# A change to a kernel

A Trainium2 kernel in raw Bass. Each change is traced through the code before it is run; then its result is given, and at the end why.

## The inputs

From the reference program:

~~~python
D_MODEL = 1024
BATCH = 1
SEQ = 1024
DEPTH = 2
DEC_BATCH = 1
DEC_SEQ = 32
PAST_LEN = 2048
CHUNK = 64
A_HEADS = 4
A_HEAD_DIM = 64
A_WIDTH = A_HEADS * A_HEAD_DIM
A_CHUNK = 128
B_HEADS = 8
B_KV_HEADS = 2
HEAD_DIM = 64
B_WIDTH = B_HEADS * HEAD_DIM
B_KV_WIDTH = B_KV_HEADS * HEAD_DIM
IDX_HEADS = 4
IDX_DIM = 64
TOPK_MAX = 256
Q_BLOCK = 128
ROPE_THETA = 10000.0
C_GROUPS = 4
C_WIDTH = 256
CONV_WIDTH = 31
MIX_WIDTH = A_WIDTH + B_WIDTH + C_WIDTH
D_FF = -(-(8 * D_MODEL) // (3 * 256)) * 256
N_MOD = 6
EPS = 1e-6
IN_SIZES = (2 * A_WIDTH, B_WIDTH, B_KV_WIDTH, B_KV_WIDTH, IDX_HEADS * IDX_DIM, IDX_DIM, IDX_HEADS, 2 * C_WIDTH)
N_IN = 2 * A_WIDTH + B_WIDTH + 2 * B_KV_WIDTH + IDX_HEADS * IDX_DIM + IDX_DIM + IDX_HEADS + 2 * C_WIDTH
kernel_name = 'hybrid_streaming_encoder_step'
_drawn_inputs = setup_inputs
def setup_inputs(seed: int = 0) -> dict:
    key = jax.random.key(seed)
    kk = jax.random.split(key, 26)
    nrm = lambda k, shape, s: jax.random.normal(k, shape, jnp.float32) * s
    return {
        'x_prompt': nrm(kk[0], (BATCH, SEQ, D_MODEL), 1.0),
        'x_sample': nrm(kk[1], (DEC_BATCH, DEC_SEQ, D_MODEL), 1.0),
        'cache_k': nrm(kk[2], (DEPTH, DEC_BATCH, PAST_LEN, B_KV_HEADS, HEAD_DIM), 1.0),
        'cache_v': nrm(kk[3], (DEPTH, DEC_BATCH, PAST_LEN, B_KV_HEADS, HEAD_DIM), 1.0),
        'cache_kidx': nrm(kk[4], (DEPTH, DEC_BATCH, PAST_LEN, IDX_DIM), 1.0),
        'state_conv': nrm(kk[5], (DEPTH, DEC_BATCH, CONV_WIDTH - 1, C_WIDTH), 0.5),
        'c_prompt': nrm(kk[6], (BATCH, D_MODEL), 1.0),
        'c_sample': nrm(kk[7], (DEC_BATCH, D_MODEL), 1.0),
        'w_ada': nrm(kk[8], (DEPTH, D_MODEL, N_MOD * D_MODEL), 0.5 * D_MODEL ** -0.5),
        'b_ada': nrm(kk[9], (DEPTH, N_MOD * D_MODEL), 0.01),
        'g_norm1': 1.0 + nrm(kk[10], (DEPTH, D_MODEL), 0.01),
        'g_norm2': 1.0 + nrm(kk[11], (DEPTH, D_MODEL), 0.01),
        'w_in': nrm(kk[12], (DEPTH, D_MODEL, N_IN), D_MODEL ** -0.5),
        'w_spatial': nrm(kk[13], (DEPTH, A_HEADS, A_CHUNK, A_CHUNK), A_CHUNK ** -0.5),
        'b_spatial': 1.0 + nrm(kk[14], (DEPTH, A_HEADS, A_CHUNK), 0.1),
        'w_dw': nrm(kk[15], (DEPTH, CONV_WIDTH, C_WIDTH), CONV_WIDTH ** -0.5),
        'b_dw': nrm(kk[16], (DEPTH, C_WIDTH), 0.01),
        'g_cnorm': 1.0 + nrm(kk[17], (DEPTH, C_WIDTH), 0.01),
        'w_out': nrm(kk[18], (DEPTH, MIX_WIDTH, D_MODEL), MIX_WIDTH ** -0.5),
        'w_gate': nrm(kk[19], (DEPTH, D_MODEL, D_FF), D_MODEL ** -0.5),
        'w_up': nrm(kk[20], (DEPTH, D_MODEL, D_FF), D_MODEL ** -0.5),
        'w_down': nrm(kk[21], (DEPTH, D_FF, D_MODEL), D_FF ** -0.5),
        'g_final': 1.0 + nrm(kk[22], (D_MODEL,), 0.01),
    }
def setup_inputs(seed=0):
    import zlib
    import numpy as np
    out = dict(_drawn_inputs(seed))
    spreads = {}
    factors = {'b_ada': 3.325,
     'g_norm1': 4.915,
     'g_norm2': 8.0,
     'b_spatial': 3.802,
     'b_dw': 8.0,
     'g_cnorm': 8.0,
     'g_final': 5.646}
    for name, (base, spread) in spreads.items():
        noise = np.random.default_rng([zlib.crc32(name.encode()), seed]).standard_normal(out[name].shape)
        drawn = base * np.exp(spread * noise) if base else spread * noise
        out[name] = __import__('jax').numpy.asarray(drawn.astype(out[name].dtype))
    for name, factor in factors.items():
        out[name] = (out[name] * factor).astype(out[name].dtype)
    return out
~~~

## The kernel

This version passes the check below. Parts that the changes do not touch are left out, as marked.

~~~python
from contextlib import ExitStack
import numpy as np
import concourse.bass as bass
from concourse import mybir
ALU = mybir.AluOpType
ACT = mybir.ActivationFunctionType
AX = mybir.AxisListType
F32 = mybir.dt.float32
F32R = mybir.dt.float32r
BF16 = mybir.dt.bfloat16
U32 = mybir.dt.uint32
P = 128
D = 1024
KD = D // P
SEQ, DEC, PAST = 1024, 32, 2048
TOK = SEQ + DEC
NT, TW = 3, TOK // 3
DEPTH = 2
HD = 64
QB = SEQ // P
FF = 22
GROUPS = (6, 5, 6, 5)
# ... lines 23 to 25 left out
CB = 32
HPB = 1 + SEQ // CB + 2
HPW = HPB * CB
# ... lines 29 to 32 left out
SEARCHED = list(range(2, QB))
WIDTHS = [(i + 1) * P for i in SEARCHED] + [SAMPLE_KEYS]
SC_AT = [sum(WIDTHS[:n]) for n in range(len(WIDTHS) + 1)]
NSRCH = len(WIDTHS)
BITS = 31
PAIRS_IN = {4: (0, 7), 5: (7, 14), 6: (14, 20)}
# ... lines 39 to 42 left out
ST_GATE, ST_SAMPLED, ST_CONV = 0, 2, 3
# ... lines 44 to 60 left out
OUT_STRIPS = 8
ROTATED = [S_KIW, S_QI0, S_QI1, S_K, S_Q0, S_Q1, S_Q2, S_Q3]
COPIED = [S_CA0, S_CG0, S_CA1, S_CG1, S_AV0, S_AV1, S_AU0, S_AU1, S_V]
FIRST_OUT = IN_STRIPS
FIRST_FF = FIRST_OUT + OUT_STRIPS
STRIPS = FIRST_FF + 2 * FF + len(GROUPS) * KD
# ... lines 67 to 73 left out
V_G1, V_G2, V_BADA, V_BDW, V_GCN, V_BS = 0, 8, 16, 64, 128, 130
V_COLS = 386
# ... lines 76 to 82 stand in the diff
        self.sem, self.per_layer, self.first = sem, per_layer, first
    def at(self, l, n):
        assert not isinstance(n, int) or isinstance(l, int) or n + self.first > 0
        return l * self.per_layer + (n + self.first)
def build(nc, a, o):
    a, o = dict(a), dict(o)
    with ExitStack() as ctx:
        def signal(name, per_layer, first=0):
            return Signal(ctx.enter_context(nc.semaphore(name)), per_layer, first)
        base = nc.sbuf_base + (-nc.sbuf_base) % 64
        end = nc.sbuf_usable_end
        def place(name, off, shape, dt):
            size = int(np.prod(shape[1:])) * (2 if dt == BF16 else 4)
            assert base + off + size <= end, (name, base + off + size - end)
            return nc.alloc_sbuf_tensor_at(name, shape, dt, offset=base + off)
        X_O = 0
        H_O = X_O + KD * TILE
        RING_O = H_O + 2 * KD * TILE
        R_O = RING_O + 5 * 4096
# ... lines 102 to 119 left out
        w_ada0 = [place(f"w_ada0_{s}", o, [P, 4, D], F32) for s, o in enumerate((H_O, H_O + 16384, R_O, R_O + 16384))]
# ... lines 121 to 127 left out
        assert CW_O + CONV_SLOTS * 4096 <= R_O + 6 * TILE
        ada_row = [place(f"ada_row{s}", R_O + 8 * TILE + s * 2048, [2, 4 * P], F32) for s in range(2)]
        qi = place("qi", R_O + 6 * TILE, [P, 2, TOK], F32)
        ki = place("ki", R_O + 8 * TILE, [P, TOK], F32)
        notsel = place("notsel", R_O + 6 * TILE, [P, SC_AT[-1]], BF16)
        SC_O = R_O + 9 * TILE
        score = place("score", SC_O, [P, SC_AT[-1]], F32)
        kcache = place("kcache", SC_O, [P, PAST], F32)
        vcache = place("vcache", SC_O + PAST * 4, [P, PAST // P, 2, P], F32)
        Z_O = SC_O + SC_AT[-1] * 4
        swapped = place("swapped", Z_O, [P, TOK], F32)
        wiT = place("wiT", Z_O + ZB, [P, TOK], F32)
        co = place("co", Z_O + ZB, [P, SEQ // CB + 1, CB], F32)
        st_tmp = place("st_tmp", Z_O + ZB, [P, TOK], F32)
        rank = place("rank", Z_O, [P, SEQ], F32)
        rank_samp = place("rank_samp", SC_O, [P, SAMPLE_KEYS], F32)
        CS_O = Z_O + 2 * ZB
# ... lines 145 to 151 stand in the diff
        sumsq = place("sumsq", H_O + (KD + 7) * TILE, [P, TOK], F32)
        rstd = place("rstd", R_O + 3 * TILE, [P, TOK], F32)
        xn = [place(f"xn{s}", R_O + (4 + s) * TILE, [P, TOK], F32) for s in range(2)]
        hf = [place(f"hf{s}", R_O + (6 + s) * TILE, [P, TOK], F32) for s in range(2)]
        m_hi = place("m_hi", R_O, [P, KD, TOK], F32R)
        m_lo = place("m_lo", R_O + KD * TILE, [P, KD, TOK], F32R)
        a_hi = place("a_hi", R_O, [P, GROUPS[0], TOK], F32R)
        a_lo = place("a_lo", R_O + GROUPS[0] * TILE, [P, GROUPS[0], TOK], F32R)
        silu = place("silu", R_O + 2 * GROUPS[0] * TILE, [P, TOK], F32)
        act_f = place("act_f", R_O + (2 * GROUPS[0] + 1) * TILE, [P, TOK], F32)
        at = [CS_O + 2 * TILE]
        def small(name, shape, dt):
            t = place(name, at[0], shape, dt)
# ... lines 165 to 171 stand in the diff
        qi_samp = small("qi_samp", [P, 2 * DEC], F32)
        ones_r = small("ones_r", [P, P], F32R)
        neg_ident = small("neg_ident", [P, 4, P], BF16)
        neg_fold = small("neg_fold", [DEC, 4, DEC], BF16)
        notsel_diag = small("notsel_diag", [P, P], BF16)
        fold = small("fold", [P, DEC], F32)
        wsel = small("wsel", [P, DEC], F32)
        wcol = small("wcol", [P, 1], F32)
        wi = small("wi", [P, QB + 1, 4], F32)
        cond_in = small("cond_in", [P, KD, 2], F32)
        cond = small("cond", [P, KD, 2], F32)
        mod_raw = small("mod_raw", [P, 2, 48], F32)
# ... lines 184 to 189 stand in the diff
        relu = probs
        s_sgn = small("s_sgn", [P, NSRCH], F32)
        s_rank = small("s_rank", [P, NSRCH], F32)
        s_need = small("s_need", [P, NSRCH], F32)
        s_thr = small("s_thr", [P, NSRCH], U32)
        s_cand = small("s_cand", [P, NSRCH], U32)
        s_cnt = small("s_cnt", [P, NSRCH], F32)
# ... lines 197 to 203 stand in the diff
        mean_w = con[:, C_MEAN:C_MEAN + P]
        def tiles3(bank):
# ... lines 206 to 208 left out
        def stat_parts(s):
            if s == ST_SAMPLED:
                return [(src[:, :, SEQ:TOK], st_tmp[:, at:at + 2 * DEC].rearrange("p (a b) -> p a b", a=2),
                         ps[:, 6, at:at + 2 * DEC].rearrange("p (a b) -> p a b", a=2)) for src, at in ((gv, 0), (cy, 2 * DEC))]
            src = gv[:, s - ST_GATE, 0:SEQ] if s < ST_SAMPLED else cy[:, s - ST_CONV, 0:SEQ]
            return [(src.rearrange("p (a b) -> p a b", a=2), st_tmp[:, 0:SEQ].rearrange("p (a b) -> p a b", a=2), ps[:, 6:8, :])]
        DMA = 16
        const_loaded = signal("const_loaded", 0)
        x_loaded = signal("x_loaded", 0)
        consts_made = signal("consts_made", 0)
        cond_ready = signal("cond_ready", 0)
        vec_loaded = signal("vec_loaded", DMA)
        rot_loaded = signal("rot_loaded", DMA)
        wsp_loaded = signal("wsp_loaded", DMA)
# ... lines 223 to 236 stand in the diff
        rms_summed = signal("rms_summed", 2)
        rstd_ready = signal("rstd_ready", 2)
# ... lines 239 to 241 left out
        w_loaded = signal("w_loaded", STRIPS * DMA)
        w_hi_ready = signal("w_hi_ready", STRIPS)
        w_ready = signal("w_ready", STRIPS, 1)
        w_used = signal("w_used", STRIPS, 2)
# ... lines 246 to 253 left out
        ki_twice = signal("ki_twice", DMA)
        ki_stored = signal("ki_stored", DMA)
# ... lines 256 to 307 left out
        silu_ready = signal("silu_ready", FF, 1)
        act_ready = signal("act_ready", FF, 1)
        a_hi_ready = signal("a_hi_ready", FF)
        a_ready = signal("a_ready", FF)
        x_fed = signal("x_fed", len(GROUPS) * KD, 1)
# ... lines 313 to 315 left out
        G_STRIP = [FIRST_FF + 2 * sum(GROUPS[:g]) + g * KD for g in range(len(GROUPS))]
# ... lines 317 to 319 left out
        DOTS = [(n, i, c, min(512, (i + 1) * P - c), hp) for n, i in enumerate(SEARCHED)
# ... lines 321 to 323 left out
        def settle(eng):
            eng.sem_inc(carried.sem, 1)
# ... lines 326 to 328 left out
        def _(sp):
            sp.dma_start(con[:], a["consts"]).then_inc(const_loaded.sem, 16)
# ... lines 331 to 342 stand in the diff
                    settle(sp)
                    sp.dma_start(w_raw[:, 0:nk, :], src).then_inc(w_loaded.sem, 16)
                def load_ada(m, slot):
                    sp.wait_ge(ada_used.sem, ada_used.at(l, m - 1))
                    settle(sp)
                    sp.dma_start(w_ada[slot][:], a["w_ada"][l, m]).then_inc(ada_loaded[slot].sem, 16)
                load_strip(0, a["w_in"][l, 0])
                sp.wait_ge(x_fed.sem, x_fed.at(l, 0))
                sp.wait_ge(ada_used.sem, ada_used.at(l, 0))
                settle(sp)
                sp.dma_start(vec[:], a["vec"][l]).then_inc(vec_loaded.sem, 16)
# ... lines 354 to 360 left out
                for j in range(IN_STRIPS):
# ... lines 362 to 383 left out
                    if j == 9:
# ... lines 385 to 387 left out
                        sp.dma_start(o["cs"][l], hp[:, :, HPW - CW + 1:HPW]).then_inc(conv_stored.sem, 16)
# ... lines 389 to 405 left out
                def bring_back(d):
                    sp.dma_start(x[:, d, :], a["x"][:, d, :] if l == 0 else a["xs"][:, d, :]).then_inc(x_back[d // 4].sem, 16)
# ... lines 408 to 413 stand in the diff
                settle(sp)
                sp.dma_start(kcache[:], a["kcache"][l]).then_inc(kv_cached.sem, 16)
# ... lines 416 to 419 left out
                for j in range(1, OUT_STRIPS):
                    load_strip(FIRST_OUT + j, a["w_out"][l, j])
                    if j == 1:
                        sp.wait_ge(c_ready.sem, c_ready.at(l, 2))
                        settle(sp)
                        for d in range(4, KD):
# ... lines 426 to 433 stand in the diff
                            load_strip(G_STRIP[g] + e, a["w_up"][l, G_BLOCK[g], e])
                    with sp.Fori(1, nf) as f:
# ... lines 436 to 446 left out
            for i in range(KD):
                sp.wait_ge(h_hi_ready.sem, h_hi_ready.at(DEPTH, i + 1))
# ... lines 449 to 451 left out
            for done in (ki_stored, kv_stored, av_stored, conv_stored):
                sp.wait_ge(done.sem, done.at(DEPTH, 0))
        @block.gpsimd
        def _(pool):
            for l in range(DEPTH):
                def split_lo(j, slot):
                    pool.wait_ge(w_hi_ready.sem, w_hi_ready.at(l, j + 1))
                    nc.gpsimd.tensor_tensor(w_lo[slot][:], w_raw[:], w_hi[slot][:].bitcast(F32), ALU.subtract)\
                        .then_inc(w_ready.sem, 1)
                def rotate(n):
                    j = ROTATED[n]
                    rows = 64 if j == S_KIW else P
                    dst = ki[0:64, :] if j == S_KIW else qi[:, j - S_QI0, :] if j <= S_QI1 else k[:] if j == S_K else q[:, j - S_Q0, :]
                    pool.wait_ge(z_rot.sem, z_rot.at(l, n + 1))
                    nc.gpsimd.tensor_tensor(swapped[0:rows, :], swapped[0:rows, :], cossin[0:rows, 1, :], ALU.mult).then_inc(z_sin.sem, 1)
                    pool.wait_ge(z_sin.sem, z_sin.at(l, n + 1))
                    nc.gpsimd.tensor_tensor(dst, dst, swapped[0:rows, :], ALU.add).then_inc((idx_rot if n < 3 else kv_rot).sem, 1)
# ... lines 469 to 475 left out
                for j in range(2, IN_STRIPS):
# ... lines 477 to 479 left out
                    if j == S_QI1 + 2:
                        pool.wait_ge(wsp_loaded.sem, wsp_loaded.at(l, 16))
                        settle(pool)
                        nc.gpsimd.affine_select(out=wsp[:], in_=wsp[:], compare_op=ALU.is_ge, fill=0.0, base=0,
                                                pattern=[[0, 4], [1, P]], channel_multiplier=-1).then_inc(wsp_masked.sem, 1)
                    if j - 2 in (S_CG0, S_CG1):
                        m = (S_CG0, S_CG1).index(j - 2)
                        pool.wait_ge(z_act.sem, z_act.at(l, COPIED.index(j - 2) + 1))
                        for dst, t0, n in ((HP0, 0, SEQ), (HPS, SEQ, DEC)):
                            last = nc.gpsimd.tensor_tensor(hp[:, m, dst:dst + n], hp[:, m, dst:dst + n], sg[:, t0:t0 + n], ALU.mult)
                        last.then_inc(hp_ready.sem, 1)
                rotate(6)
                rotate(7)
# ... lines 493 to 498 stand in the diff
                        split_lo(n * 2 + (FIRST_OUT + 2 + e), e)
        @block.scalar
        def _(act):
            def power(dst, src, exponent, bias, scale, view=lambda v: v):
                nc.scalar.activation(view(dst), src, ACT.Ln, bias=bias, scale=scale)
                act.drain()
                return nc.scalar.activation(dst, dst, ACT.Exp, scale=exponent)
            def square(kk, e):
                nc.scalar.activation(sq[e][:], x[:, kk, :], ACT.Square).then_inc(sq_ready.sem, 1)
            def norm(l, which, final=False):
                c0 = KD * which
                if which == 0 and not final:
                    split_hi(l, 0, 0)
                nc.scalar.preload_act_table_set(LN_EXP)
                act.wait_ge(rms_summed.sem, rms_summed.at(l, which + 1))
                power(rstd[:], tiles3(3), -0.5, eps[:, 0:1], 1.0 / D, as3).then_inc(rstd_ready.sem, 1)
                for kk in range(KD):
# ... lines 516 to 524 left out
                    if kk == 0 and which == 0:
                        act.wait_ge(mod_ready.sem, mod_ready.at(l, 1))
                    for c, (t0, t1) in enumerate(((0, SEQ), (SEQ, TOK))):
                        nc.scalar.activation(hf[kk % 2][:, t0:t1], xn[kk % 2][:, t0:t1], ACT.Identity,
                                             bias=mod[:, 3 * which, kk, c:c + 1], scale=gain[:, which, kk, c:c + 1])
                    act.drain()
                    nc.scalar.copy(h_hi[:, kk, :], hf[kk % 2][:]).then_inc(h_hi_ready.sem, 1)
            def split_hi(l, j, slot):
                act.wait_ge(w_loaded.sem, w_loaded.at(l, (j + 1) * 16))
                if isinstance(j, int) and j == FIRST_OUT:
                    act.wait_ge(w_used.sem, w_used.at(l, j))
                else:
                    act.wait_ge(w_used.sem, w_used.at(l, j - 1))
                nc.scalar.copy(w_hi[slot][:], w_raw[:]).then_inc(w_hi_ready.sem, 1)
            def square_fed(l, kk, n, e):
                act.wait_ge(x_fed.sem, x_fed.at(l, n))
                act.wait_ge(sq_taken.sem, sq_taken.at(l, kk + (KD - 1)))
                square(kk, e)
            act.wait_ge(const_loaded.sem, 32)
            nc.scalar.activation(cond[:], cond_in[:], ACT.Silu).then_inc(cond_ready.sem, 1)
            def ada_row_out(n):
                act.wait_ge(ada0_pe.sem, n + 1)
                if n >= 2:
# ... lines 548 to 567 stand in the diff
                norm(l, 0)
                split_hi(l, 1, 1)
# ... lines 570 to 575 left out
                def count(step, scores):
                    act.wait_ge(cand_ready.sem, cand_ready.at(l, step + 1))
                    for n in scores:
                        rows = P if n < PSRCH else DEC
                        last = nc.scalar.activation(notsel[0:rows, SC_AT[n]:SC_AT[n + 1]],
                                                    score[0:rows, SC_AT[n]:SC_AT[n + 1]], ACT.Sign, scale=-1.0,
                                                    bias=s_cand[0:rows, n:n + 1].bitcast(F32),
                                                    accum_out=s_cnt[0:rows, n:n + 1])
# ... lines 584 to 600 left out
                for j in range(IN_STRIPS):
                    bank = strip_bank(j)
                    if j == S_KIW:
                        act.wait_ge(w_used.sem, w_used.at(l, j + 1))
                        nc.scalar.copy(as3(wiT[64:68, :]), ps[64:68, bank:bank + NT, 0:TW]).then_inc(wi_rows.sem, 1)
                    if j in COPIED:
                        act.wait_ge(w_used.sem, w_used.at(l, j + 1))
                        if j in (S_CA0, S_CA1):
# ... lines 609 to 613 left out
                            nc.scalar.copy(hp[:, m, HPS:HPW], ps[:, bank + 2, SEQ - 2 * TW:TW]).then_inc(z_act.sem, 1)
# ... lines 615 to 620 left out
                        else:
                            dst = {S_AV0: gv[:, 0, :], S_AV1: gv[:, 1, :], S_AU0: gu[:, 0, :], S_AU1: gu[:, 1, :]}[j]
                            nc.scalar.activation(as3(dst), tiles3(bank), ACT.Gelu).then_inc(z_act.sem, 1)
# ... lines 624 to 668 left out
                for t, (i, kb) in enumerate(S_UNITS):
# ... lines 670 to 672 left out
                            searched += 1
                    if kb < SEARCH_BESIDE.get(i, 0):
# ... lines 675 to 680 stand in the diff
                for t, (c, w) in enumerate(SAMPLE_CHUNKS):
                    rows = min(P, w)
# ... lines 683 to 687 left out
                for kk in range(KD):
                    if kk == KD - 4:
                        for m in range(2):
                            act.wait_ge(st_done.sem, st_done.at(l, ST_CONV + m + 1))
                            nc.scalar.activation(mix[:, 6 + m, :], cy[:, m, :], ACT.Silu,
                                                 scale=vec[:, V_GCN + m:V_GCN + m + 1]).then_inc(c_ready.sem, 1)
# ... lines 694 to 696 left out
                with act.Fori(0, KD // 2) as d:
                    for e in range(2):
                        split_hi(l, d * 2 + (FIRST_OUT + 2 + e), e)
                        act.wait_ge(x_mixed.sem, x_mixed.at(l, d * 2 + (e + 1)))
# ... lines 701 to 708 stand in the diff
                        act.wait_ge(w_used.sem, w_used.at(l, j + 1))
                        act.wait_ge(act_ready.sem, act_ready.at(l, f + G_BLOCK[g]))
                        nc.scalar.activation(as3(silu[:]), tiles3(0), ACT.Silu).then_inc(silu_ready.sem, 1)
                        split_hi(l, j + 2, 0)
                        act.wait_ge(act_ready.sem, act_ready.at(l, f + (G_BLOCK[g] + 1)))
                        act.wait_ge(x_fed.sem, x_fed.at(l, KD * g))
# ... lines 715 to 724 left out
            act.wait_ge(x_fed.sem, x_fed.at(DEPTH, 0))
            norm(DEPTH, 0, final=True)
        @block.tensor
        def _(pe):
            def rms(l, which):
                pe.wait_ge(sumsq_ready.sem, sumsq_ready.at(l, which + 1))
# ... lines 731 to 734 left out
            def strip(l, j, slot, bank, nk, hi, lo, k_ready=None, beside=None):
                pe.wait_ge(w_ready.sem, w_ready.at(l, j + 1))
                for kk in range(nk):
                    if k_ready is not None:
                        pe.wait_ge(k_ready[0].sem, k_ready[0].at(l, k_ready[1] + kk + 1))
                    for p, (wt, mv) in enumerate(((w_hi, hi), (w_hi, lo), (w_lo, hi))):
# ... lines 741 to 744 left out
                    if kk == nk - 1:
                        last.then_inc(w_used.sem, 1)
# ... lines 747 to 750 left out
            pe.wait_ge(consts_made.sem, 1)
            def turn_ada(n):
                pe.wait_ge(ada0_row.sem, n + 1)
                for e in range(4):
                    m = 4 * n + e
                    last = nc.tensor.matmul(ps[:, 7, 2 * m:2 * m + 2], ada_row[n % 2][:, e * P:(e + 1) * P], ident[0:2, 0:2],
# ... lines 757 to 768 stand in the diff
                    turn_ada(n - 1)
            turn_ada(ADA_PE - 1)
            for l in range(DEPTH):
# ... lines 772 to 836 left out
                for j in range(IN_STRIPS):
# ... lines 838 to 848 left out
                    def beside(kk):
                        if j in PAIRS_IN:
                            first, end = PAIRS_IN[j]
# ... lines 852 to 865 left out
                    if j == S_QI1:
                        pe.wait_ge(mod_ready.sem, mod_ready.at(l, 1))
# ... lines 868 to 900 left out
                def selection(i, c0, w):
                    if i in SEARCHED:
                        s0 = SC_AT[SEARCHED.index(i)]
# ... lines 904 to 1027 left out
                for g, nf in enumerate(GROUPS):
                    with pe.Fori(0, nf) as f:
                        for e, taken in enumerate((silu_ready, act_ready)):
                            pe.wait_ge(x_fed.sem, x_fed.at(l, KD * g))
# ... lines 1032 to 1034 left out
                    with pe.Fori(0, KD // 2) as d:
                        for e in range(2):
                            pe.wait_ge(x_fed.sem, x_fed.at(l, d * 2 + (KD * g + e - 1)))
                            strip(l, d * 2 + (G_STRIP[g] + 2 * nf + e), e, 3 * e, nf, a_hi, a_lo,
                                  (a_ready, G_BLOCK[g]) if e == 0 else None)
            rms(DEPTH, 0)
        @block.vector
        def _(dve):
            def norm(l, which, final=False):
# ... lines 1044 to 1050 stand in the diff
                        if kk >= 2:
                            dve.wait_ge(h_hi_ready.sem, h_hi_ready.at(l, c0 + kk - 1))
                        nc.vector.tensor_tensor(xn[kk % 2][:], x[:, kk, :], rstd[:], ALU.mult).then_inc(xn_ready.sem, 1)
# ... lines 1054 to 1057 left out
            def add_square(value, e):
                dve.wait_ge(sq_ready.sem, value)
                nc.vector.tensor_tensor(sumsq[:], sumsq[:], sq[e][:], ALU.add).then_inc(sq_taken.sem, 1)
                dve.drain()
            def modulate(w, m):
                for c in range(2):
                    last = nc.vector.scalar_tensor_tensor(out=junk[:] if c == 0 else w, in0=w, scalar=1.0,
                                                          in1=cond_row[:, c, :], op0=ALU.mult, op1=ALU.mult,
                                                          accum_out=mod_raw[:, c, bass.ds(m, 1)])
                return last
            def next_layer(l, f, c):
                slot = c % 2
# ... lines 1070 to 1086 stand in the diff
                dve.sem_inc(passed.sem, 1)
            nc.vector.memset(eps[:], EPS)
            nc.vector.memset(score[:], 0.0)
            nc.vector.memset(s_cnt[:], 0.0)
            nc.vector.memset(w_raw[:], 0.0)
            nc.vector.tensor_copy(ones_r[:], ones)
            for b in range(4):
                nc.vector.tensor_scalar(neg_ident[:, b, :], ident, -BIG, None, ALU.mult)
                nc.vector.tensor_scalar(neg_fold[:, b, :], ident[0:DEC, 0:DEC], -BIG, None, ALU.mult)
                nc.vector.tensor_copy(fold[DEC * b:DEC * (b + 1), :], ident[DEC * b:DEC * (b + 1), DEC * b:DEC * (b + 1)])
            nc.vector.tensor_copy(notsel_diag[:], con[:, C_NSD:C_NSD + P])
            dve.drain()
            dve.sem_inc(consts_made.sem, 1)
            dve.wait_ge(x_loaded.sem, 16)
            nc.vector.memset(sumsq[:], 0.0)
            dve.drain()
# ... lines 1103 to 1115 stand in the diff
                                  ps[:, 7, 0:8 * ADA_PE].rearrange("p (m c) -> p c m", c=2)).then_inc(ada_used.sem, 2)
            dve.drain()
            cos = cossin[:, 0, :]
            swap_pairs = [i ^ 1 for i in range(32)]
            for l in range(DEPTH):
                norm(l, 0)
                def rotate(bank, rows, dst, before):
                    z = ps[0:rows, bank:bank + NT, 0:TW]
                    nc.vector.tensor_tensor(as3(dst), z, as3(cos[0:rows, :]), ALU.mult)
# ... lines 1125 to 1127 left out
                def count(out_col, n, scalar, compare):
                    rows = P if n < NSRCH - 1 else DEC
                    nc.vector.tensor_scalar(notsel[0:rows, SC_AT[n]:SC_AT[n + 1]], score[0:rows, SC_AT[n]:SC_AT[n + 1]],
                                            scalar, None, compare, ALU.add, accum_out=out_col[0:rows, n:n + 1])
# ... lines 1132 to 1171 left out
                def finish_search(n0, n1):
                    for n in range(n0, n1):
                        if n in ON_ACT:
                            rows = P if n < PSRCH else DEC
                            nc.vector.tensor_scalar(notsel[0:rows, SC_AT[n]:SC_AT[n + 1]], score[0:rows, SC_AT[n]:SC_AT[n + 1]],
                                                    s_thr[0:rows, n:n + 1].bitcast(F32), None, ALU.is_gt, ALU.add,
                                                    accum_out=s_cnt[0:rows, n:n + 1])
# ... lines 1179 to 1225 left out
                def take_conv(group):
# ... lines 1227 to 1233 left out
                    nc.vector.tensor_tensor(co[:, n:n + 1, c:c + 8].rearrange("p b c -> p c b"), made[:, :, n + 1:n + 2],
                                            bias, ALU.add).then_inc(conv_taken.sem, 1)
# ... lines 1236 to 1244 left out
                for j in range(IN_STRIPS):
                    bank = strip_bank(j)
                    if j in ROTATED:
                        dve.drain()
                        dve.wait_ge(w_used.sem, w_used.at(l, j + 1))
# ... lines 1250 to 1257 left out
                    if j == S_QI1:
# ... lines 1259 to 1267 left out
                        nc.vector.tensor_scalar(wsel[:], fold[:], wcol[:, 0:1], None, ALU.mult).then_inc(wi_ready.sem, 1)
# ... lines 1269 to 1284 left out
                    if j == 6:
                        for sn, i in enumerate(SEARCHED):
                            s0 = SC_AT[sn] + i * P + 64
# ... lines 1288 to 1290 left out
                    if j + 1 == SAMPLE_IN:
                        for c, (c0, w) in enumerate(samp_chunks):
                            dve.wait_ge(samp_sum.sem, samp_sum.at(l, c + 1))
                            s0 = SC_AT[NSRCH - 1] + c0
                            nc.vector.tensor_copy(score[0:DEC, s0:s0 + w], ps[0:DEC, 7, 0:w]).then_inc(samp_taken.sem, 1)
# ... lines 1296 to 1317 left out
                for m in range(2):
# ... lines 1319 to 1329 left out
                    nc.vector.tensor_tensor(mix[:, m, :], mix[:, m, :], gu[:, m, :], ALU.mult).then_inc(gated.sem, 1)
# ... lines 1331 to 1375 left out
                for i in range(QB):
                    if i + 1 < QB:
# ... lines 1378 to 1388 left out
                        elif i >= 2:
                            select(i, score[:, 0:WIDTHS[i]]).then_inc(sel_ready.sem, 1)
                            assert SC_AT[i] >= WIDTHS[i]
# ... lines 1392 to 1395 left out
                for c, (c0, w) in enumerate(SAMPLE_CHUNKS):
# ... lines 1397 to 1400 left out
                nc.vector.tensor_reduce(smax_s[:, :, N_SL], smax_s[:, :, 0:N_SL], AX.X, ALU.max)
                dve.drain()
# ... lines 1403 to 1408 stand in the diff
                        .then_inc(m_ready.sem, 1)
                def add_gated(which, d, bank, done):
                    for c, dst, src in (
# ... lines 1412 to 1414 left out
                        last = nc.vector.scalar_tensor_tensor(out=dst, in0=src, scalar=mod[:, which, d, c:c + 1],
                                                              in1=dst, op0=ALU.mult, op1=ALU.add)
# ... lines 1417 to 1422 left out
                with dve.Fori(0, KD // 2) as d:
                    for e in range(2):
                        dve.wait_ge(w_used.sem, w_used.at(l, d * 2 + (FIRST_OUT + e + 1)))
# ... lines 1426 to 1428 left out
                for g, nf in enumerate(GROUPS):
                    with dve.Fori(0, nf) as f:
                        dve.wait_ge(w_used.sem, w_used.at(l, f * 2 + (G_STRIP[g] + 2)))
                        dve.wait_ge(silu_ready.sem, silu_ready.at(l, f + (G_BLOCK[g] + 1)))
                        nc.vector.tensor_tensor(as3(act_f[:]), as3(silu[:]), tiles3(3), ALU.mult).then_inc(act_ready.sem, 1)
                        dve.wait_ge(a_hi_ready.sem, a_hi_ready.at(l, f + (G_BLOCK[g] + 1)))
# ... lines 1435 to 1442 stand in the diff
                        nc.vector.memset(sumsq[:], 0.0)
                        dve.drain()
                    with dve.Fori(0, KD // 2) as d:
                        for e in range(2):
                            dve.wait_ge(w_used.sem, w_used.at(l, d * 2 + (G_STRIP[g] + 2 * nf + e + 1)))
                            add_gated(5, d * 2 + e, 3 * e, x_fed)
# ... lines 1449 to 1451 left out
            norm(DEPTH, 0, final=True)
# ... lines 1453 to 1464 left out
def kernel(**inputs):
# ... lines 1466 to 1488 left out
    vec = np.concatenate([
# ... lines 1490 to 1519 left out
        "w_ada0": strips(A["w_ada"], KD)[0, 0:4 * ADA_PE].reshape(4 * ADA_PE, P, D),
# ... lines 1521 to 1543 left out
    kk = got["k"].reshape(DEPTH, 2, HD, TOK)[:, :, back].transpose(0, 3, 1, 2)
# ... lines 1545 to 1551 left out
~~~

## The check

Each version is built for the chip and then run in the instruction-level simulator with its race detector on. The run must end, and the outputs must be finite and agree with the reference within bounds. A version can fail by a data race, a semaphore race, a deadlock, NaN or inf, wrong values, a read of memory that it has not written, or a refusal by the build. The simulator fills memory that was never written with NaN and refuses most reads of bytes that still belong to an earlier tile.

## Change 1, to the kernel above

~~~diff
--- before.py
+++ after.py
@@ -76,7 +76,9 @@
 C_ID, C_ONES, C_MEAN, C_WK, C_GF, C_NSD = 0, P, 2 * P, 3 * P, 3 * P + 4 * NSRCH, 3 * P + 4 * NSRCH + 8
 C_COLS = C_NSD + P
 TILE = TOK * 4
-ADA_PE, ADA_DVE = 8, 4
+ADA_PE, ADA_DVE = 3, 1
+ADA_FIRST = 4 * (ADA_PE + ADA_DVE)
+ADA_SLOTS, ADA_FROM = 3, 3
 ZB = 4352
 class Signal:
     def __init__(self, sem, per_layer, first=0):
@@ -145,7 +147,9 @@
         cossin = place("cossin", CS_O, [P, 2, TOK], F32)
         negmax = place("negmax", CS_O, [P, 8, P], F32R)
         recip = place("recip", CS_O + 4096, [64, 2, 512], F32)
-        cond_row = place("cond_row", Z_O, [P, 2, D], F32)
+        ada_later = [place(f"ada_later{s}", o, [P, D], F32)
+                     for s, o in enumerate((X_O, X_O + 4096, X_O + 4 * TILE + 2 * HPW * 4))]
+        ada_prod = [place(f"ada_prod{s}", X_O + 8192 + s * 4096, [P, D], F32) for s in range(2)]
         w_ada = [place(f"w_ada{s}", CS_O + s * 4096, [P, D], F32) for s in range(2)]
         junk = place("junk", Z_O - 4 * D, [P, D], F32)
         sq = [place(f"sq{s}", H_O + (KD + 5 + s) * TILE, [P, TOK], F32) for s in range(2)]
@@ -165,7 +169,6 @@
             at[0] += int(np.prod(shape[1:])) * (2 if dt == BF16 else 4)
             at[0] += -at[0] % 32
             return t
-        print("FREE", base, end, end-base-at[0], at[0])
         vec = small("vec", [P, V_COLS], F32)
         con = small("con", [P, C_COLS], F32)
         q_samp = small("q_samp", [P, 4 * DEC], F32)
@@ -184,6 +187,7 @@
         mod = small("mod", [P, 6, KD, 2], F32)
         gain = small("gain", [P, 2, KD, 2], F32)
         eps = small("eps", [P, 1], F32)
+        cond_row = small("cond_row", [P, 2, D], F32)
         smax2 = small("smax2", [P, 2, 2, 8], F32)
         smax_s = small("smax_s", [P, 2, N_SL + 1], F32)
         probs = [small(f"probs{s}", [P, 2, 512], F32) for s in range(2)]
@@ -197,7 +201,6 @@
         s_keep = small("s_keep", [P, NSRCH], U32)
         s_bit = small("s_bit", [P, 1], U32)
         s_tmp = small("s_tmp", [P, NSRCH], F32)
-        print("FREE AFTER SMALL", end-base-at[0], at[0], SC_AT[-1]*4, CS_O)
         ps = ctx.enter_context(nc.psum_tensor("ps", [P, 8, 512], F32))
         ident = con[:, C_ID:C_ID + P]
         ones = con[:, C_ONES:C_ONES + P]
@@ -223,14 +226,16 @@
         wsp_masked = signal("wsp_masked", 1)
         ada0_loaded = [signal(f"ada0_loaded{s}", 0) for s in range(4)]
         ada0_pe = signal("ada0_pe", 0)
-        ada0_dve = signal("ada0_dve", 0)
         ada0_row = signal("ada0_row", 0)
         ada0_turned = signal("ada0_turned", 0)
-        row_loaded = signal("row_loaded", DMA, DMA)
-        row_ready = signal("row_ready", 1, 1)
+        row_loaded = signal("row_loaded", 0)
+        row_ready = signal("row_ready", 0)
+        later_loaded = [signal(f"later_loaded{s}", 0) for s in range(ADA_SLOTS)]
+        later_times = signal("later_times", 0)
+        later_used = signal("later_used", 0)
         ada_loaded = [signal(f"ada_loaded{s}", 24 * DMA) for s in range(2)]
         ada_used = signal("ada_used", 48, 2)
-        mod_ready = signal("mod_ready", 1)
+        mod_ready = signal("mod_ready", 2)
         sq_ready = signal("sq_ready", 2 * KD, KD)
         sq_taken = signal("sq_taken", 2 * KD, KD)
         sumsq_ready = signal("sumsq_ready", 2)
@@ -331,12 +336,7 @@
             sp.dma_start(cond_in[:], a["cond"]).then_inc(const_loaded.sem, 16)
             sp.dma_start(x[:], a["x"]).then_inc(x_loaded.sem, 16)
             sp.dma_start(cond_row[:], a["cond_row"]).then_inc(row_loaded.sem, 16)
-            for n in range(ADA_DVE):
-                if n >= 2:
-                    sp.wait_ge(ada0_dve.sem, n - 1)
-                m = 4 * (ADA_PE + n)
-                sp.dma_start(w_ada0[n % 2][:], a["w_ada"][DEPTH - 1, m:m + 4].rearrange("m p k -> p m k"))\
-                    .then_inc(ada0_loaded[n % 2].sem, 16)
+            sp.dma_start(w_ada0[0][:], a["w_ada"][DEPTH - 1, 4 * ADA_PE:ADA_FIRST].rearrange("m p k -> p m k")).then_inc(ada0_loaded[0].sem, 16)
             for l in range(DEPTH):
                 def load_strip(j, src, nk=KD):
                     sp.wait_ge(w_ready.sem, w_ready.at(l, j))
@@ -408,6 +408,13 @@
                 sp.wait_ge(gated.sem, gated.at(l, 2))
                 sp.wait_ge(av_stored.sem, av_stored.at(l, 16))
                 settle(sp)
+                if l == 0:
+                    for m in range(ADA_FIRST, 48):
+                        n = m - ADA_FIRST
+                        if n >= ADA_SLOTS:
+                            sp.wait_ge(later_used.sem, n - ADA_SLOTS + 1)
+                        sp.dma_start(ada_later[n % ADA_SLOTS][:], a["w_ada"][DEPTH - 1, m]).then_inc(later_loaded[n % ADA_SLOTS].sem, 16)
+                    sp.wait_ge(later_used.sem, 48 - ADA_FIRST)
                 for d in range(4):
                     bring_back(d)
                 sp.wait_ge(sel_ready.sem, sel_ready.at(l, NSRCH))
@@ -426,8 +433,6 @@
                             bring_back(d)
                 for e in range(2):
                     load_strip(FIRST_FF + e, a["w_up"][l, 0, e])
-                sp.wait_ge(w_used.sem, w_used.at(l, FIRST_FF))
-                sp.dma_start(cond_row[:], a["cond_row"]).then_inc(row_loaded.sem, 16)
                 for g, nf in enumerate(GROUPS):
                     if g:
                         for e in range(2):
@@ -493,6 +498,16 @@
                 split_lo(FIRST_OUT, 0)
                 pool.wait_ge(w_used.sem, w_used.at(l, IN_STRIPS))
                 nc.gpsimd.memset(vaug[:, :, :, HD:P], 1.0).then_inc(vaug_ones.sem, 1)
+                if l == 0:
+                    for n in range(48 - ADA_FIRST):
+                        m = ADA_FIRST + n
+                        pool.wait_ge(later_loaded[n % ADA_SLOTS].sem, (n // ADA_SLOTS + 1) * 16)
+                        w = ada_later[n % ADA_SLOTS]
+                        if n >= 2:
+                            pool.wait_ge(later_used.sem, n - 1)
+                        for c, dst in enumerate((ada_prod[n % 2], w)):
+                            last = nc.gpsimd.tensor_tensor(dst[:], w[:], cond_row[:, c, :], ALU.mult)
+                        last.then_inc(later_times.sem, 1)
                 split_lo(FIRST_OUT + 1, 1)
                 with pool.Fori(0, (STRIPS - FIRST_OUT - 2) // 2) as n:
                     for e in range(2):
@@ -548,20 +563,16 @@
                     act.wait_ge(ada0_turned.sem, n - 1)
                 nc.scalar.copy(ada_row[n % 2][:], ps[0:2, n % 2, :]).then_inc(ada0_row.sem, 1)
             for n in range(ADA_PE):
-                if n >= 2:
-                    ada_row_out(n - 2)
-                act.dma_start(w_ada0[2 + n % 2][:], a["w_ada0"][4 * n:4 * n + 4].rearrange("m p k -> p m k"))\
-                    .then_inc(ada0_loaded[2 + n % 2].sem, 16)
-                if n == 1:
-                    act.wait_ge(consts_made.sem, 1)
-                    act.wait_ge(x_loaded.sem, 16)
-                    for kk in range(KD):
-                        if kk >= 2:
-                            act.wait_ge(sq_taken.sem, kk - 1)
-                        square(kk, kk % 2)
-                    act.wait_ge(row_loaded.sem, 16)
-                    nc.scalar.activation(cond_row[:], cond_row[:], ACT.Silu).then_inc(row_ready.sem, 1)
-            for n in range(ADA_PE - 2, ADA_PE):
+                act.dma_start(w_ada0[1 + n][:], a["w_ada0"][4 * n:4 * n + 4].rearrange("m p k -> p m k")).then_inc(ada0_loaded[1 + n].sem, 16)
+            act.wait_ge(consts_made.sem, 1)
+            act.wait_ge(x_loaded.sem, 16)
+            for kk in range(KD):
+                if kk >= 2:
+                    act.wait_ge(sq_taken.sem, kk - 1)
+                square(kk, kk % 2)
+            act.wait_ge(row_loaded.sem, 16)
+            nc.scalar.activation(cond_row[:], cond_row[:], ACT.Silu).then_inc(row_ready.sem, 1)
+            for n in range(ADA_PE):
                 ada_row_out(n)
             for l in range(DEPTH):
                 act.wait_ge(x_fed.sem, x_fed.at(l, 0))
@@ -675,6 +686,12 @@
                         count(searched, [PSRCH])
                         searched += 1
                     exponentials(t, P, PLACE["S", t], 512)
+                    if l == 0 and 0 <= t - ADA_FROM < 48 - ADA_FIRST:
+                        n = t - ADA_FROM
+                        act.wait_ge(later_times.sem, n + 1)
+                        for c, src in enumerate((ada_prod[n % 2], ada_later[n % ADA_SLOTS])):
+                            last = nc.scalar.activation(src[:], src[:], ACT.Copy, accum_out=mod_raw[:, c, ADA_FIRST + n:ADA_FIRST + n + 1])
+                        last.then_inc(later_used.sem, 1)
                     if kb == i:
                         reciprocals(i, t + 1, 2, 512)
                 assert searched == 2 * BITS
@@ -701,8 +718,6 @@
                         act.wait_ge(sq_taken.sem, sq_taken.at(l, d * 2 + (e - 1)))
                         square(d * 2 + e, e)
                 norm(l, 1)
-                act.wait_ge(row_loaded.sem, row_loaded.at(l, 16))
-                nc.scalar.activation(cond_row[:], cond_row[:], ACT.Silu).then_inc(row_ready.sem, 1)
                 for g, nf in enumerate(GROUPS):
                     with act.Fori(0, nf) as f:
                         j = f * 2 + G_STRIP[g]
@@ -757,12 +772,12 @@
                                             start=True, stop=True)
                 last.then_inc(ada0_turned.sem, 1)
             for n in range(ADA_PE):
-                pe.wait_ge(ada0_loaded[2 + n % 2].sem, (n // 2 + 1) * 16)
+                pe.wait_ge(ada0_loaded[1 + n].sem, 16)
                 if n >= 2:
                     pe.wait_ge(ada0_row.sem, n - 1)
                 for kk in range(KD):
                     last = nc.tensor.matmul(ps[0:2, n % 2, :], cond[:, kk, :],
-                                            w_ada0[2 + n % 2][:, :, kk * P:(kk + 1) * P],
+                                            w_ada0[1 + n][:, :, kk * P:(kk + 1) * P],
                                             start=(kk == 0), stop=(kk == KD - 1))
                 last.then_inc(ada0_pe.sem, 1)
                 if n >= 1:
@@ -1044,7 +1059,10 @@
                 c0 = KD * which
                 dve.sem_inc(sumsq_ready.sem, 1)
                 if which == 0 and not final:
-                    modulation(l)
+                    dve.wait_ge(vec_loaded.sem, vec_loaded.at(l, 16))
+                    modulation(l, 0, 0, 2)
+                    if l:
+                        modulation(l, 1, 2, 6)
                 dve.wait_ge(rstd_ready.sem, rstd_ready.at(l, which + 1))
                 for kk in range(KD + 1):
                     if kk < KD:
@@ -1070,17 +1088,16 @@
                 dve.wait_ge(ada_loaded[slot].sem, ada_loaded[slot].at(l, (f + (c // 2 + 1)) * 16))
                 modulate(w_ada[slot][:], f * 2 + c).then_inc(ada_used.sem, 1)
                 dve.drain()
-            def modulation(l):
-                dve.wait_ge(vec_loaded.sem, vec_loaded.at(l, 16))
-                b_ada = vec[:, V_BADA:V_BADA + 48].rearrange("p (s k) -> p s k", s=6)
+            def modulation(l, which, s0, s1):
+                b_ada = vec[:, V_BADA + KD * s0:V_BADA + KD * s1].rearrange("p (s k) -> p s k", k=KD)
                 for c in range(2):
-                    nc.vector.tensor_tensor(mod[:, :, :, c], mod_raw[:, c, :].rearrange("p (s k) -> p s k", s=6), b_ada,
-                                            ALU.add)
+                    nc.vector.tensor_tensor(mod[:, s0:s1, :, c], mod_raw[:, c, KD * s0:KD * s1].rearrange("p (s k) -> p s k", k=KD),
+                                            b_ada, ALU.add)
                 dve.drain()
-                for which, g0 in enumerate((V_G1, V_G2)):
-                    for c in range(2):
-                        last = nc.vector.scalar_tensor_tensor(out=gain[:, which, :, c], in0=mod[:, 3 * which + 1, :, c],
-                                                              scalar=1.0, in1=vec[:, g0:g0 + KD], op0=ALU.add, op1=ALU.mult)
+                g0 = (V_G1, V_G2)[which]
+                for c in range(2):
+                    last = nc.vector.scalar_tensor_tensor(out=gain[:, which, :, c], in0=mod[:, 3 * which + 1, :, c],
+                                                          scalar=1.0, in1=vec[:, g0:g0 + KD], op0=ALU.add, op1=ALU.mult)
                 last.then_inc(mod_ready.sem, 1)
             dve.wait_ge(const_loaded.sem, 32)
             for passed in (x_fed, w_ready, w_used, w_used, silu_ready, act_ready):
@@ -1103,13 +1120,9 @@
             for kk in range(KD):
                 add_square(kk + 1, kk % 2)
             dve.wait_ge(row_ready.sem, 1)
-            for n in range(ADA_DVE):
-                dve.wait_ge(ada0_loaded[n % 2].sem, (n // 2 + 1) * 16)
-                for e in range(4):
-                    last = modulate(w_ada0[n % 2][:, e], 4 * (ADA_PE + n) + e)
-                    if e < 3:
-                        dve.drain()
-                last.then_inc(ada0_dve.sem, 1)
+            dve.wait_ge(ada0_loaded[0].sem, 16)
+            for e in range(4):
+                modulate(w_ada0[0][:, e], 4 * ADA_PE + e)
                 dve.drain()
             dve.wait_ge(ada0_turned.sem, ADA_PE)
             nc.vector.tensor_copy(mod_raw[:, :, 0:4 * ADA_PE],
@@ -1403,6 +1416,9 @@
                 dve.wait_ge(st_ready.sem, st_ready.at(l, N_S))
                 spread(2, smax_s[:, :, N_SL])
                 output(QB, 3, DEC, SEQ, TOK)
+                if l == 0:
+                    dve.wait_ge(later_used.sem, 48 - ADA_FIRST)
+                    modulation(l, 1, 2, 6)
                 for kk in range(KD):
                     dve.wait_ge(m_hi_ready.sem, m_hi_ready.at(l, kk + 1))
                     nc.vector.tensor_tensor(m_lo[:, kk, :], mix[:, kk, :], m_hi[:, kk, :].bitcast(F32), ALU.subtract)\
@@ -1435,8 +1451,6 @@
                         nc.vector.tensor_tensor(a_lo[:, f, :], act_f[:], a_hi[:, f, :].bitcast(F32), ALU.subtract)\
                             .then_inc(a_ready.sem, 1)
                         dve.drain()
-                        if g == 0:
-                            dve.wait_ge(row_ready.sem, row_ready.at(l, 1))
                         for e in range(2):
                             next_layer(l, f, G_ADA[g] + e)
                     if g == len(GROUPS) - 1:
~~~

### Trace

**Step 1. Inventory, in diff order.**
- Constants: ADA_PE 8→3, ADA_DVE 4→1; ADA_FIRST=16, ADA_SLOTS=3, ADA_FROM=3.
- `cond_row` leaves `Z_O` for the small area. New `ada_later[0..2]` and `ada_prod[0..1]` lie in the x area.
- Prints removed.
- Signals: `ada0_dve` removed; `row_loaded`/`row_ready` single-use; `later_loaded[3]`, `later_times`, `later_used` new; `mod_ready` two per layer.
- SP: one `w_ada0[0]` load; 32 later loads in layer 0; the `cond_row` reload and its `w_used` wait removed.
- Pool: 32 pairs of products.
- ACT: three `w_ada0` loads in slots 1..3; one Silu of `cond_row`; 32 pairs of Copy with `accum_out`.
- PE: slots 1..3, banks 0/1 and 7.
- DVE: `modulation` split into s 0:2 and 2:6; row_ready wait in FFN removed.

**Step 2. Does the small area fit?** TILE=4224, R_O=33792+67584+20480=121856, SC_O=159872. Widths sum to 4224+2080=6304 columns, so Z_O=185088, CS_O=193792, and small starts at 202240. Padded to 32: vec 1568, con 2208, q_samp 512, qi_samp 256, ones_r 512, neg_ident 1024, neg_fold 256, notsel_diag 256, fold 128, wsel 128, wcol 32, wi 160, cond_in and cond 128, mod_raw 384, mod 384, gain 128, eps 32: 8096. Then cond_row 8192, smax2 128, smax_s about 160 (N_SL unseen), probs 8192, nine s_ items 288: 25056. The end is about 227296. The old end, about 219104, passed, so the 16 KiB scratch is not being withheld here (about 208 KiB would have refused it). Against 224 KiB = 229376 about 2 KiB remains, less the unseen base. It probably fits; the exact end is not printed.

**Step 3. Start-up.** Slots: H_O, H_O+16384, R_O, R_O+16384, each 16384 bytes. `sq` starts at H_O+54912 and `ada_row` at R_O+33792, so no overlap. PE n=0,1,2 waits 16 on slot 1+n; n=2 reuses bank 0 after `ada0_row` ≥ 1. ACT row 2 waits `ada0_turned` ≥ 1 before rewriting `ada_row[0]`. DVE waits `ada0_turned` ≥ 3 and copies 24 columns of bank 7 into mod_raw 0:12. DVE fills 12..15 from slot 0, with a drain each.
Can `rstd` (R_O+12672) overwrite slot 2 too early? ACT writes it after `rms_summed`, which PE increments after its ada matmuls, and matmuls complete in program order. `h_hi` over slots 0 and 1 waits for `mod_ready`. Closed.
Of DVE's work, ACT's squares need `consts_made` and `add_square`, which both precede DVE's `row_ready` wait; no cycle.

**Step 4. Columns.** 0:16 are s=0,1, exactly what `modulation(0,0,0,2)` and gain 0 need (index 1). Columns 16..47 give s=2..5; gain 1 reads s=4. The host slice `0:4 * ADA_PE` gives 12 rows, matching three loads.

**Step 5. mod_ready.** Layer 0 raises it to 1, then 2; layer 1 to 3, 4. ACT and PE wait at(0,1)=1 and at(1,1)=3. The third increment comes from `modulation(1,0)`, which supplies norm 0. ACT's norm(0,1) has no `mod_ready` wait; does it see gain 1? DVE writes it before the x_mixed work, whose `add_square` drains, and only then raises `sumsq_ready`; ACT waits `rms_summed` behind that. `add_gated` reading mod s=2 follows the drain inside `modulation`. Ordered.

**Step 6. x-area bytes.** ada_later 0: 0..4096, 1: 4096..8192, products 8192..16384, all inside x tiles 0..3 (16896), which the passing code may overwrite after the same `gated` and `av_stored` waits. Slot 2 starts at 16896+8960=25856 and ends at 29952, directly past a 2×HPW block. What else occupies that range is in omitted lines; the offset does not overlap a block of `hp`'s size if `hp` begins at tile 4. This remains the least visible placement.
Do returning x tiles collide? Tiles 0..3 come after `later_used` ≥ 32, and the others later still.

**Step 7. The later pipeline.** n=0: load slot 0; Pool waits 16, multiplies to prod 0, then in place; times=1; ACT Copies both, used=1. n=3: SP waits used ≥ 1, slot 0 goes to 32, Pool waits (1+1)*16. n=2 on Pool waits used ≥ 1 before prod 0. n=31: slot 1, waits used ≥ 29, Pool waits 176; ACT makes used=32. Each slot's semaphore has one DMA in flight, so no increments mix.
The in-place second product reads w after the first reads it: the same core owns the same partitions and begins the next instruction after finishing its share, so no cross-core hazard. Pool writes SBUF only. One increment on the second product covers the first for ACT, as each core works in order. `cond_row` reaches Pool through `row_ready`, DVE, `mod_ready` and the whole input phase.

**Step 8. ACT side.** Causal units number 1+…+8=36 if `S_UNITS` holds them all; t=3..34 serves n=0..31. The Trainium skill's ScalarE page puts copy in every table set, so Exp's set suffices. `count` reuses an `accum_out` column across steps, so the accumulator overwrites rather than adds.

**Step 9. Deadlock?** ACT t=3 needs `gated` ≥ 2 through SP and Pool. Unit 3 is (2,0), whose `negmax` DVE makes in its i loop, after the gating loop; so gating is already over. Could Pool be stuck in `split_lo(FIRST_OUT, 0)` while SP waits for `later_used`? The passing Pool makes `vaug_ones` after that split, and value matmuls need it before the searches end; so w_out strip 0 must already be loaded before SP's `sel_ready` wait, and lines 408 to 413 hold no such load. It therefore lies above the new block. `kcache` now waits for unit 34's Copy; prompt units do not read it, and unit 34's scores are issued ahead of the sample's. PE's look-ahead is omitted, but ACT's exponentials for unit 34 need its own scores and the value matmuls of earlier units, not `kcache`.

**Step 10. Removed waits.** SP's wait on `w_used` for FIRST_FF guarded `cond_row` at Z_O, but also preceded `load_ada` into CS_O. The strip load before remains: it waits `w_ready.at(l, FIRST_FF+1)`, whose split waited for use of out strip 6, which needs all of mix. `negmax` and `recip` are dead by then. The FFN `row_ready` wait is unneeded, since `cond_row` is written once. mod_raw is read by `modulation(0,1)` before `next_layer` rewrites it on the same engine.

**Step 11. Weighing.** No printed line yields a fault. The riskiest new access is slot 2 at 25856, behind the `gated`/`av_stored` waits, with occupants unseen; for the rest, `sp.wait_ge(later_used.sem, 48 - ADA_FIRST)` closes the return of x. The second risk is the roughly 2 KiB space margin. The version is expected to pass.

Verdict before the run: it passes the check (chance of passing: 80 in 100).

### Result

The version failed with a data race.

~~~text
RaceCondition: Single-core race (core 0)
WRITE(w_raw_61) without proper synchronization with prior op WRITE(w_raw_61) that updates w_loaded to 16, but this WRITE only waited on w_loaded >= 0. The prior op is SDMA packets on HWDGE queue of SP (qSPDynamicHW) engines 0,1,2,3,4,5,6,7,8,9,10,11,12,13,14,15 (#5 on engine 0).
Prior Instruction I-160 :  SP DMACopy out=[dt.float32@w_raw_61_set:[[1024, 128], [1, 1024]]] in=[dt.float32@in_w_in_set:[[1024, 128], [1, 1024]]] queue=qSPDynamicHW mode=Copy oob_is_err=True cce_op=AluOpType.bypass single_packet=False ant_dge_precooked=True  update:S[w_loaded]+=16
Current Instruction I-11731 : DVE Memset out=[dt.float32@w_raw_61_set:[[1024, 128], [1, 1024]]] mode=Const constant=0 
~~~

## Trying a fix

The message pairs SP's I-160, the `w_in` load into `w_raw` that raises `w_loaded` to 16, with DVE's I-11731, the start-up `memset(w_raw[:], 0.0)`, which had waited for `w_loaded` >= 0, thus for nothing. `load_strip(0, ...)` waits for `w_ready.at(0, 0)` = 1, but DVE gives that count in its `passed` loop, ahead of the memset. Before the change SP also waited for `ada0_dve` >= 1 and >= 2, raised after the memset and its drains; removing those waits exposed the load. A repair must put the load after the memset. `consts_made` already follows the memset and a drain, so SP can wait for it without moving DVE's code. The next printed load, `vec`, waits for `ada_used` = 2, raised later still; loads behind it follow on SP.

~~~diff
--- before.py
+++ after.py
@@ -338,4 +338,5 @@
             sp.dma_start(cond_row[:], a["cond_row"]).then_inc(row_loaded.sem, 16)
             sp.dma_start(w_ada0[0][:], a["w_ada"][DEPTH - 1, 4 * ADA_PE:ADA_FIRST].rearrange("m p k -> p m k")).then_inc(ada0_loaded[0].sem, 16)
+            sp.wait_ge(consts_made.sem, 1)
             for l in range(DEPTH):
                 def load_strip(j, src, nk=KD):
~~~

The first strip load now follows the drained memset. DVE reaches `consts_made` after only `const_loaded` >= 32, and SP issues those loads before the new wait, so no cycle arises and no count or space total moves. The remaining risk is a second fault that the early stop hid, chiefly `ada_later[2]` over bytes whose users are not printed, or the order of the late copies and products. That keeps the chance below certainty. Chance of passing: 77 in 100.

The patched version passed the check.

The run confirms that the load of strip 0 is ordered behind the memset; the patched version was not run on a chip. This is a cure: the order is real, through `dve.drain()` and `consts_made`. SP also waits for the copies and masks made after that memset, so their overlap with the load is given up. The credit for `w_ready` is still raised ahead of the memset; moving it behind the drain is another place to mend. The try's "must" is too strict: by the message the load writes the same 1024 columns of `w_raw` on 128 partitions as the memset, so dropping the memset would end this race as well; whether left-out lines read `w_raw` sooner cannot be seen here.

## Why change 1 failed

A credit given at the start states that a buffer is free, so every start-up write to that buffer must have finished before it, unless the taker of the credit waits for that write in another way, as the patched SP does. The code and the message decide this. The order that `ada0_dve` gave was accidental, from a loop about other buffers. The drain waits for the engine to go idle, as the Trainium skill's page on PSUM says. A chip is exposed too (not run): the memset, queued behind that of the 6304-column `score`, may zero a landed strip.

The trace in hindsight. Step 10 looked only at the removed waits for `w_used` and `row_ready`. Step 1 had recorded "`ada0_dve` removed", yet no later step asked what `sp.wait_ge(ada0_dve.sem, n - 1)` had held back. Step 3 walked the start-up for PE, ACT and DVE and did not look at SP's next load, `load_strip(0, ...)`, nor at the place where DVE gives its credit.

Step 11's "No printed line yields a fault" is false for that reason. Its two named risks, slot 2 and space, were not what failed, and the patched version passed with both unchanged. The recounted numbers hold: 6304 columns, CS_O 193792, slot 2 at 25856, and 176 for n = 31; the end near 227296 remains an estimate, since `N_SL` is not printed.

To carry over. When a change deletes waits, list each one and find what the same engine issues behind it; if that is gated only by an initial credit, check that the credit is given after the start-up writes to the buffer it frees have finished.
